# A change to a kernel

A Trainium2 kernel in raw Bass. Each change is traced through the code before it is run; then its result is given, and at the end why.

## The inputs

From the reference program:

~~~python
D_MODEL = 1024
BATCH = 1
SEQ = 512
DEPTH = 2
PLE_DIM = 256
N_EVEN = (DEPTH + 1) // 2
N_ODD = DEPTH // 2
RG_WIDTH = 512
RG_BLOCKS = 8
RG_BLOCK = RG_WIDTH // RG_BLOCKS
RG_CONV = 4
RG_C = 8.0
ML_HEADS = 4
ML_HEAD_DIM = 128
ML_WIDTH = ML_HEADS * ML_HEAD_DIM
ML_CONV = 4
ML_CHUNK = 64
HY_IN = 2 * RG_WIDTH + 4 * ML_WIDTH + 2 * ML_HEADS
HY_MIX = RG_WIDTH + ML_WIDTH
AT_HEADS = 16
AT_KV_HEADS = 4
AT_HEAD_DIM = 64
WINDOW = 128
ROPE_THETA = 10000.0
AT_QKV = (AT_HEADS + 2 * AT_KV_HEADS) * AT_HEAD_DIM
FF_DIM = 3 * D_MODEL
FF_CONV = 3
EPS = 1e-6
N_MIXERS = 4
MACARON_W = 0.5
D_FF = 2816
ROPE_BASE = 10000.0
REL_BUCKETS = 32
REL_MAX_DIST = 128
MLA_HEADS = 16
MLA_Q_RANK = 384
MLA_KV_RANK = 256
MLA_NOPE = 64
MLA_ROPE = 32
MLA_V = 64
MLA_Q_BLOCK = 128
RWKV_HEAD = 64
RWKV_HEADS = D_MODEL // RWKV_HEAD
RWKV_DECAY_LORA = 64
RWKV_A_LORA = 64
RWKV_GATE_LORA = 160
RWKV_GN_EPS = 64e-5
MOBA_HEADS = 16
MOBA_HEAD_DIM = D_MODEL // MOBA_HEADS
MOBA_BLOCK = 256
def setup_inputs(seed=0):
    out = dict(first_inputs(seed))
    for name, value in second_inputs(seed + 1).items():
        if name != "x":
            out[name + "_2"] = value
    return out
def setup_inputs(seed=0):
    import zlib
    import numpy as np
    out = dict(_drawn_inputs(seed))
    spreads = {}
    factors = {'norm_ple': 4.528,
     'rg_b_a': 8.0,
     'rg_b_x': 8.0,
     'ml_conv_b': 6.232,
     'at_q_norm': 8.0,
     'at_k_norm': 8.0,
     'at_sinks': 4.555,
     'ff_conv_b': 3.777,
     'mla_q_norm_2': 8.0,
     'mla_kv_norm_2': 4.984,
     'rwkv_wd1_2': 5.166,
     'rwkv_wd2_2': 4.75,
     'rwkv_a0_2': 4.839,
     'rwkv_gn_w_2': 12.382,
     'rwkv_gn_b_2': 29.003,
     'rwkv_k_k_2': 2.773,
     'rwkv_r_k_2': 3.326}
    for name, (base, spread) in spreads.items():
        noise = np.random.default_rng([zlib.crc32(name.encode()), seed]).standard_normal(out[name].shape)
        drawn = base * np.exp(spread * noise) if base else spread * noise
        out[name] = jnp.asarray(drawn.astype(out[name].dtype))
    for name, factor in factors.items():
        out[name] = (out[name] * factor).astype(out[name].dtype)
    return out
~~~

## The kernel

This version passes the check below. Parts that the changes do not touch are left out, as marked.

~~~python
from contextlib import ExitStack
import numpy as np
import concourse.bass as bass
from concourse import mybir
F32 = mybir.dt.float32
I32 = mybir.dt.int32
ALU = mybir.AluOpType
ACT = mybir.ActivationFunctionType
AX = mybir.AxisListType.X
P = 128
T = 512
NB = T // P
# ... lines 13 to 15 left out
GROUPS = 24
# ... lines 17 to 94 left out
def stream():
    tiles, place, skipped, plain = [], {}, 0, None
    for name, _, _, blocks in STAGES:
# ... lines 98 to 123 left out
        else:
            order = range(blocks)
            if name == "hy_in":
                order = [b for first, n_blocks in HY_PARTS.values() for b in range(first, first + n_blocks)]
# ... lines 128 to 131 left out
            if name == "rw_in":
                order = [b for first, n_blocks in RW_PARTS.values() for b in range(first, first + n_blocks)]
# ... lines 134 to 168 left out
    return sum(what is None for what, _ in STREAM[:n + 1])
# ... lines 170 to 181 left out
def up_parts(ff):
    first = [(p, what) for what in ("P1", "P2") for p in range(2)]
    first += [(0, what) for what in ("P3", "P5", "P6", "P7", "P4")] + [(1, what) for what in PARTS[2:]]
    return first + [(p, what) for p in range(2, ff) for what in PARTS]
def sum_buffers():
    place, before, last, turn = {}, {}, {}, 0
# ... lines 188 to 241 left out
def ada_block(g):
    n, first = divmod(g, GROUPS)
    return AT[f"up{(1, 4)[n]}"][2] + n * FFN_BLOCKS + 48 * first + 24
# ... lines 245 to 257 left out
CONSTS = {"ident": 128, "pick": 4 * NB, "ones": 128, "halves": 128, "turn": 128, "turn_mla": 128, "upto": 128,
          "before_t": 128, "level5": 128, "centre": 128, "heads": 64, "of_heads": 256, "sel": 512, "band": 256, "causal": 128}
# ... lines 260 to 264 left out
def constants():
# ... lines 266 to 280 left out
    c["level5"] = ((i[:, None] >> 5) % 2 == 1) * ((i[None, :] >> 5) == (i[:, None] >> 5) - 1) * 1.0
# ... lines 282 to 298 left out
def build(nc, io):
    with ExitStack() as ctx:
# ... lines 301 to 303 left out
        def S(name):
            if name not in names:
                names[name] = ctx.enter_context(nc.semaphore(name))
            return names[name]
        X = sb("residual", DB, T)
        H = sb("normed", DB, T)
# ... lines 310 to 316 left out
        D = sb("area_d", 10, T)
        RW = D[:, 0:5, :]
# ... lines 319 to 326 left out
        SC = D[:, 5:8, :].rearrange("p a t -> p (a t)")
        SA = D[:, 8:10, :]
# ... lines 329 to 331 left out
        def const(name, j=0, n=P):
            return C[:, CAT[name] + j * n:CAT[name] + (j + 1) * n]
        product_full, small_full = S("product_full"), S("small_full")
# ... lines 335 to 338 left out
        def sbank(s):
            return bank[4 + s % 4]
# ... lines 341 to 344 left out
        def sfull(eng, s):
            eng.wait_ge(small_full, s + 1)
# ... lines 347 to 377 left out
        def sums_of(name, p):
            x = (D[:, 5:9, :], B[:, 20:24, :], D[:, 0:4, :])[SUM_BUFFER[name, p]]
            return x.rearrange("p s (i c) -> p s i c", c=P)
        HALF = T // 2
        b_halves = B.rearrange("p a (e t) -> p (a e) t", t=HALF)
        tm_halves = TM.rearrange("p a (e t) -> p (a e) t", t=HALF)
        d_halves = D.rearrange("p a (e t) -> p (a e) t", t=HALF)
        h_halves = H.rearrange("p a (e t) -> p (a e) t", t=HALF)
        half0, half1 = slice(0, HALF), slice(HALF, T)
# ... lines 387 to 396 left out
        def z_of(p):
            return D[:, p % 2, :]
        GATE, UPPER = D[:, 2, :], D[:, 3, :]
        def upper_of(p):
            return D[:, 3 + p % 2, :]
# ... lines 402 to 433 left out
        def ada_sum(g):
            early, late = (B[:, 12, :], B[:, 13, :], D[:, 9, :], GV), (SQ[:, 0, :], SQ[:, 1, :], RB, EX)
            n = g % GROUPS
            x = (D[:, 4, :], EX, B[:, 12, :], B[:, 13, :])[n - 20] if n >= 20 else (late if n // 4 % 2 else early)[n % 4]
# ... lines 438 to 464 left out
        def at_probs(v):
            return (TM if v % 8 < 4 else D)[:, v % 4, :]
# ... lines 467 to 473 left out
        def gn_small(what, j):
            return AT["rw_g"][1] + {"sum": 0, "spread": 1}[what] + j
        def gn_gate(j):
            return AT["rw_g"][0] + j
        def at_block(j):
            return 8 + j if j < 2 else j - 2
        def at_in_small(what, b):
            s = AT["at_in"][1]
            return s + ((2 * b - 1 if b else 0) if what == "sum" else 2 * b + 2 - (b == 9))
        MLAG = 3
        def mla_query(r, part=0):
            return AT["mla_q"][0] + 3 * r + part
        def mla_scores(u):
            return bank[4 + u % 4]
        def mla_turned(u):
            return bank[u % 2]
        MLA_MASK = D[:, 4, :]
        def mla_output(w):
            return bank[2 + w % 2][:, 0:P]
        def mla_probs(v):
            return (TM if v % 8 < 4 else D)[:, v % 4, 0:(v // 2 % NB + 1) * P]
        def mla_columns(what, w):
            o = 8 * ("max", "sum", "one").index(what) + 2 * (w % 4)
            return SM[:, o:o + 2]
        STEPS = [(c, g) for c in range(NB) for g in range(4)]
        HEAD = 64
        low_scratch = nc.dram_tensor("low_scratch", (P, 64 * P), F32).ap()
        inverse_scratch = nc.dram_tensor("inverse_scratch", (2, 2, P, 1024), F32).ap()
        def rw_in(what, j=0):
            return AT["rw_in"][0] + RW_PRODUCTS[what] + (2 * j if what in ("w2", "a2") else j)
        def rw_in_small(what, j):
            return AT["rw_in"][1] + {"spread": 0, "low": 8, "bonus": 40}[what] + j
        def mixed_with(what, k):
            place = ("k", "w1", "a1", "g", "v", "r").index(what)
            return 3 * DB + 2 * k + place - 1 if what in ("a1", "g") else DB * (place + 1) + k + 1
        def first_mixed(k, half):
            return DB * half + k + 1
        KEY_SUMS, KEY_NORM = bank[4][:, 0:64], D[:, 9, 416:480]
        def chunk(c):
            return slice(c * P, (c + 1) * P)
        def by_head(x):
            return x.rearrange("p (e t) -> p e t", t=P)
        def staging(n):
            return D[:, 3 + n % 2, :]
        small_blocks = [D[:, 5:7, :].rearrange("p a t -> p (a t)"), D[:, 0:2, :].rearrange("p a t -> p (a t)")]
        inverses = [D[:, 7:9, :].rearrange("p a t -> p (a t)"), SQ.rearrange("p a t -> p (a t)")]
        rank_one = D[:, 9, 0:256]
        columns_of = D[:, 9, 256:512]
        MIDDLE, MINUS_MIDDLE, BEFORE, FROM_START, ENDS = \
            (columns_of[:, 32 * n:32 * n + 32].rearrange("p (j c) -> p j c", c=NB) for n in range(5))
        CARRY = SM[:, 0:32].rearrange("p (j c) -> p j c", c=NB)
# ... lines 525 to 532 stand in the diff
        TO_Y = [[H[:, 3 * q + 1 + half, :] for half in range(2)] for q in range(2)]
        flat = D[:, 6:9, :].rearrange("p a t -> p (a t)")
        TOK = [flat[:, 768 * q:768 * q + 768].rearrange("p (b t) -> p b t", t=P) for q in range(2)]
        Z = D[:, 5, 256:512].rearrange("p (z v) -> p z v", v=HEAD)
        U = D[:, 9, 256:512].rearrange("p (e v) -> p e v", v=HEAD)
        START = [D[:, 0, 256 * q:256 * q + 256].rearrange("p (b t) -> p b t", t=P) for q in range(2)]
        STATE = RB[:, :].rearrange("p (j v) -> p j v", v=HEAD)
        RW_SMALL, RW_PRODUCT = {}, {}
        for i in range(-1, 16):
            for what, step in (("low32", i + 1), ("z", i), ("inv32", i + 1), ("inv32_t", i + 1), ("u", i),
                               ("low64", i + 1), ("state", i if i < 12 else -1), ("inv64_t", i + 1),
                               ("sum", i if i < 15 else -1)):
                if 0 <= step < 16:
                    RW_SMALL[what, step] = AT["rw"][1] + len(RW_SMALL)
            for what, step in (("to_z0", i + 1), ("to_z1", i + 1), ("to_y0", i + 1), ("to_y1", i + 1), ("y", i),
                               ("values", i + 1), ("keys", i + 1 if i + 1 < 12 else -1)):
                if 0 <= step < 16:
                    RW_PRODUCT[what, step] = AT["rw"][0] + len(RW_PRODUCT)
        RW_SMALL["sum", 15] = gn_small("sum", 0)
        block = ctx.enter_context(nc.Block())
        @block.sync
        def _(sp):
            for k in range(DB):
                sp.dma_start(X[:, k, :], X_T[k * P:(k + 1) * P, :]).then_inc(S(f"x_landed{k}"), 16)
            sp.dma_start(C[:, 0:EARLY], io["constants"][:, 0:EARLY]).then_inc(S("first_constants_landed"), 16)
            tiles = io["weights"]
            rw_tile = PLACE[AT["rw_in"][2] + RW_PARTS["k"][0]][0]
            def gather_low(g):
                for q in range(2):
                    sp.wait_ge(S(f"low_stored{q}"), 32 * (g + 1))
                if g == 2:
                    full(sp, rw_in("a2", 7))
                for b in range(4):
                    source = low_scratch[32 * b:32 * b + 32, 16 * g * P:16 * (g + 1) * P]\
                        .rearrange("s (q t) -> q s t", t=P)[:, :, 32 * b:32 * b + 32]
                    first = 32 * b + 16 * (g % 2)
                    sp.dma_start(small_blocks[g // 2][first:first + 16, :].rearrange("q (s t) -> q s t", t=32), source)\
                        .then_inc(S(f"blocks_gathered{g // 2}"), 16)
            def store_inverses(h):
                sp.wait_ge(S("inverted"), 2 * h + 2)
                sp.dma_start(inverse_scratch[h, 0], inverses[h]).then_inc(S("inverse_stored"), 16)
                sp.dma_start(inverse_scratch[h, 1], small_blocks[h]).then_inc(S("inverse_stored"), 16)
                sp.wait_ge(S("inverse_stored"), 32 * (h + 1))
            def load_step(i):
                c, g = STEPS[i]
                if i < 2:
                    sp.wait_ge(S("blocks_cleared"), 1)
                    for q in range(2):
                        sp.wait_ge(S(f"low_stored{q}"), 16 * 8)
                else:
                    sdone(sp, RW_SMALL["inv32_t", i - 2])
                    sfull(sp, RW_SMALL["low64", i - 2])
                for n, into in ((0, D32), (1, D32T)):
                    for b in range(4):
                        first = 32 * b + 16 * (g % 2) + 4 * c
                        source = inverse_scratch[g // 2, n, first:first + 4, :].rearrange("e (t s) -> t e s", s=32)
                        rows = slice(32 * b, 32 * b + 32)
                        sp.dma_start(by_head(into[i % 2])[rows, :, rows], source).then_inc(S(f"step_landed{i % 2}"), 16)
                n = NB * g + c
                sp.dma_start(LOW_T[i % 2], low_scratch[:, n * T:(n + 1) * T]).then_inc(S(f"step_landed{i % 2}"), 16)
            for n, (_, _) in enumerate(STREAM):
# ... lines 594 to 615 left out
                for at, k, tile, place, *quarter in pieces(n):
                    lower = n == rw_tile + 6 and at == 8
                    rows, of = (slice(64, P), slice(0, 64)) if lower else (slice(0, P), slice(0, P))
                    for r in quarter:
                        rows, of = slice(32 * r, 32 * r + 32), slice(0, 32)
# ... lines 621 to 628 left out
        def _(po):
# ... lines 630 to 636 left out
            for h in range(4):
                for j in range(NB):
                    po.wait_ge(S("ml_exp"), 4 * h + j + 1)
                    w = B[:, 12 + 4 * (h % 2) + j, j * P:(j + 1) * P]
                    po.tensor_tensor(w, w, const("upto"), ALU.mult).then_inc(S("ml_masked"), 1)
# ... lines 642 to 749 left out
        def _(pe):
            at = {"m": 0, "s": 0, "w": 0, "free_inc": 0, "tiles": []}
            def mm(out, lhsT, rhs, start, stop, inc=None):
                i = pe.matmul(out, lhsT, rhs, start=start, stop=stop)
                if inc is not None:
                    i.then_inc(inc, 1)
                elif at["free_inc"]:
                    i.then_inc(tile_used, at["free_inc"])
                    at["free_inc"] = 0
# ... lines 759 to 792 left out
            def fill(out, *widths):
                for n in widths:
                    pe.matmul(out[:, 0:n], const("ident"), C[:, CAT["sel"]:CAT["sel"] + n], start=True, stop=True)
# ... lines 796 to 801 left out
            def norm_sum():
                begin("norm0")
                for k, x in ((5, RB[:, :]), (6, SQ[:, 0, :]), (7, SQ[:, 1, :])):
# ... lines 805 to 808 left out
                    for t in range(NB):
                        mm(norm_bank[:, 0:NB], x[:, t * P:(t + 1) * P], const("pick", t, NB), k == 5 and t == 0,
                           k == 7 and t == NB - 1, S("norm_summed") if k == 7 and t == NB - 1 else None)
                pe.wait_ge(S("rstd_ready"), 1)
                for t in range(NB):
                    mm(norm_bank[:, t * P:(t + 1) * P], RSTD[:, t:t + 1].to_broadcast([P, P]), const("ident"), True, True,
                       S("rstd_spread") if t == NB - 1 else None)
            def half_sum(n, half):
                if half == 0:
                    pe.wait_ge(small_done[3], at["s"] // 4)
                    pe.wait_ge(S("half_added"), n)
                    mm(half_bank(n, 0)[:, half0], const("ones"), RB[:, half0], True, False)
                    pe.wait_ge(S("half_squares"), 4 * (n - 1) + 2)
                    slot = x_order(n).index(last_halves(n)[1][0]) % 2
                    mm(half_bank(n, 0)[:, half0], const("ones"), SQ[:, slot, half0], False, True, S("norm_summed"))
# ... lines 824 to 829 left out
                for x in range(3):
# ... lines 831 to 834 left out
                    for e in range(2):
# ... lines 836 to 838 left out
                        mm(out, source, const("pick", t, NB)[:, 2 * half:2 * half + 2], x == 0 and e == 0, last,
                           S("norm_summed") if last else None)
            def half_spread(n, half):
                pe.wait_ge(S("rstd_ready"), of_norm(n) + half + 1)
                assert half
                for t in (2, 3):
                    mm(half_bank(n, half)[:, t * P:(t + 1) * P], RSTD[:, t:t + 1].to_broadcast([P, P]), const("ident"),
# ... lines 846 to 878 left out
            def project_in(n, rhs, first, stride=DB):
# ... lines 880 to 882 left out
                for half, cols in enumerate((half0, half1)):
                    for j in range(2):
                        for k in range(DB):
                            if half == 0:
                                first(j, k)
# ... lines 888 to 913 left out
            def ada_batch(b):
# ... lines 915 to 917 left out
                for e in range(4):
                    mm(bank[7][32 * e:32 * e + 32, 0:3 * P], const("ones")[:, 0:32], ada_sum(4 * b + e), True, True,
                       S("ada_moved") if e == 3 else None)
            def ada_turn(b):
                pe.wait_ge(S("ada_copied"), b + 1)
                for j in range(3):
                    i = pe.transpose(bank[7][:, j * P:(j + 1) * P], ada_rows(b)[:, j * P:(j + 1) * P], const("ident"))
# ... lines 925 to 1022 left out
            def ple(n):
# ... lines 1024 to 1039 left out
                for j, half in last_halves(n + 1):
# ... lines 1041 to 1043 left out
                    for rhs, kb, first in ((H, DB, 0), (PT, 2, DB)):
                        m = product()
                        for k in range(kb):
                            if rhs is H and half and j == 6 and k == 6:
                                half_sum(n + 1, 0)
                            mm(pbank(m)[:, cols], kept(w0 + 10 * j + first + k), rhs[:, k, cols], k == 0, k == kb - 1,
# ... lines 1050 to 1062 left out
            for j in range(12):
                project(h, DB, normed() if j == 0 else settled)
                if j == 5:
                    pe.wait_ge(S("constants_landed"), 16)
                    pe.wait_ge(S("rg_blocks_landed"), 16)
                    for r in range(4):
                        pe.wait_ge(S("conv_done"), r + 1)
                        for g in range(2):
                            s = small()
                            mm(sbank(s)[:, :], B[:, g, r * P:(r + 1) * P], B[:, 4 + r, :], True, True, small_full)
# ... lines 1073 to 1078 left out
            def gate_columns():
                pe.wait_ge(S("gate_rows"), 2)
                s = small()
                for t in range(NB):
                    i = pe.transpose(sbank(s)[:, 4 * t:4 * t + 4], A[0:4, 20, t * P:(t + 1) * P], const("ident")[0:4, 0:4])
                i.then_inc(small_full, 1)
            def gate_row(row):
                for hd in range(4):
                    s = small()
                    mm(sbank(s)[:, :], C[0:4, CAT["sel"] + hd * P:CAT["sel"] + (hd + 1) * P],
                       A[0:4, row, :], True, True, small_full)
            def scores(hd):
                for j in range(NB):
                    s = small()
                    mm(sbank(s)[:, j * P:], A[:, 4 + hd, j * P:(j + 1) * P], A[:, hd, j * P:], True, True, small_full)
            def sums(hd):
                for what in range(2):
                    s = small()
                    for j in range(NB):
# ... lines 1098 to 1100 left out
                        mm(sbank(s)[:, j * P:], A[:, 16 + j, hd * P:(hd + 1) * P] if what == 0 else const("ones"),
                           B[:, 12 + 4 * (hd % 2) + j, j * P:], j == 0, j == NB - 1, small_full if j == NB - 1 else None)
            def square_sum(hd):
                s = small()
                pe.wait_ge(S("ml_square"), hd + 1)
                mm(sbank(s)[:, :], const("ones"), SQ[:, hd % 2, :], True, True, small_full)
# ... lines 1107 to 1150 left out
            def square_sum(j):
                s = small()
                pe.wait_ge(S("at_square"), j + 1)
                mm(sbank(s)[:, :], const("halves"), SQ[:, j % 2, :], True, True, small_full)
            def turn(j):
                s = small()
                pe.wait_ge(S("at_scaled"), j + 1)
                mm(sbank(s)[:, :], const("turn"), A[:, at_block(j), :], True, True, small_full)
# ... lines 1159 to 1201 left out
            for w in range(16 + LAG + 1):
                if w < 16:
                    n, g = w // 4, w % 4
                    keys = slice((n - 1) * P, (n + 1) * P) if n else slice(0, P)
                    ms = [product(), product()]
                    for e in range(2):
                        for half in range(2):
                            rows = slice(64 * half, 64 * half + 64)
# ... lines 1210 to 1213 left out
                if 0 <= w - LAG < 16:
                    for v in (2 * (w - LAG), 2 * (w - LAG) + 1):
                        s = small()
                        pe.wait_ge(S("at_probs"), v + 1)
                        for e in range(2):
                            for b in range(0 if v >= 8 else 1, 2):
                                i = pe.transpose(sbank(s)[:, (2 * e + b) * P:(2 * e + b + 1) * P],
                                                 at_probs(v)[:, (2 * e + b) * P:(2 * e + b + 1) * P], const("ident"))
                        i.then_inc(small_full, 1)
                if w >= LAG + 1:
# ... lines 1224 to 1228 left out
                    for b in range(0 if n else 1, 2):
                        t = n - 1 + b
                        values = A[:, 12 + t // 2, t % 2 * 256 + 64 * g:t % 2 * 256 + 64 * g + 64]
                        for half in range(2):
                            turned = B[:, 12 + (2 * q + half) % 4, :].rearrange("p (e b t) -> p b e t", b=2, t=P)
                            out = sbank(ss[half])[64 * half:64 * half + 64, 0:256].rearrange("p (e t) -> p e t", t=P)
                            mm(out, values, turned[:, b], b == (0 if n else 1), b == 1, small_full if b == 1 else None)
# ... lines 1236 to 1250 left out
            for j0, n in ((0, 3), (3, 2)):
                s = small()
                for j in range(n):
                    pe.wait_ge(S("mla_square"), j0 + j + 1)
                    mm(sbank(s)[:, :], const("ones"), SQ[:, (j0 + j) % 2, :], j == 0, j == n - 1,
                       small_full if j == n - 1 else S("mla_square_used"))
            s = small()
            done(pe, AT["mla_in"][0] + 5)
            mm(sbank(s)[:, :], const("turn_mla"), B[:, 21, :], True, True, small_full)
# ... lines 1260 to 1262 left out
            def query_parts(first, heads, cols):
                m, rows = product(), P // heads
                for k in range(3):
                    if first == 0 and heads == 4:
                        pe.wait_ge(S("mla_normed"), k + 1)
                    for e in range(heads):
                        mm(pbank(m)[rows * e:rows * e + rows, :], kept(w0 + 3 * (first + e) + k)[:, cols], B[:, 16 + k, :],
                           k == 0, k == 2, product_full if k == 2 and e == heads - 1 else None)
            for r in range(5):
                if r < 4:
                    query_parts(4 * r, 4, slice(64, 96))
                    query_parts(4 * r, 2, slice(0, 64))
                    query_parts(4 * r + 2, 2, slice(0, 64))
                    leave_for(w0 + 12 * (r + 1))
                if r >= 1:
                    s = small()
                    done(pe, mla_query(r - 1))
                    mm(sbank(s)[:, :], const("turn_mla"), H[:, r - 1, :], True, True, small_full)
# ... lines 1281 to 1295 left out
            for w in range(8 * NB + MLAG + 1):
# ... lines 1297 to 1304 left out
                if 0 <= w - MLAG < 8 * NB:
                    for v in (2 * (w - MLAG), 2 * (w - MLAG) + 1):
# ... lines 1307 to 1309 left out
                        for b in range(v // 2 % NB + 1):
                            i = pe.transpose(mla_turned(v)[:, b * P:(b + 1) * P], mla_probs(v)[:, b * P:(b + 1) * P],
                                             const("ident"))
# ... lines 1313 to 1343 left out
            def key_square(j):
                pe.wait_ge(S("kk_square"), j + 1)
                for t in range(NB):
                    mm(KEY_SUMS[:, 16 * t + 2 * j:16 * t + 2 * j + 2], SQ[:, j % 2, t * P:(t + 1) * P],
                       const("halves")[:, 0:P:64], True, True, S("key_summed") if t == NB - 1 else None)
            def spread(j):
                s = small()
                pe.wait_ge(S("key_widened"), j + 1)
                for t in range(NB):
                    mm(sbank(s)[:, t * P:(t + 1) * P], SQ[:, j % 2, t * P:(t + 1) * P],
                       const("ident"), True, True, small_full if t == NB - 1 else None)
            def bonus(j):
                s = small()
                pe.wait_ge(S("bonus_product"), j + 1)
                mm(sbank(s)[:, :], const("halves"), B[:, 16 + j, :], True, True, small_full)
            def low_product(g, c):
# ... lines 1360 to 1362 left out
                for b in range(2):
                    for half in range(2):
                        rows, j = slice(64 * half, 64 * half + 64), 2 * g + b
                        mm(sbank(ss[half])[:, b * P:(b + 1) * P], B[rows, 8 + j, chunk(c)], B[rows, j, chunk(c)],
                           True, True, small_full if b else None)
            at["w"] = w0 + RW_PARTS["k"][0]
            leave_all()
            ms = [product() for j in range(4)]
            for half, cols in enumerate((half0, half1)):
                for k in range(DB):
                    pe.wait_ge(S("mixed"), first_mixed(k, half))
                    for j in range(4):
                        mm(pbank(ms[j])[:, cols], kept(at["w"] + DB * j + k), A[:, k, cols], k == 0, k == DB - 1,
                           product_full if half and k == DB - 1 else None)
                    if half == 0 and k == 1:
                        half_sum(10, 1)
                    if half == 0 and k == 3:
                        half_spread(10, 1)
            at["w"] = w0 + RW_PARTS["k"][0] + 4 * DB
            for j in range(4, DB):
                project(lambda k: A[:, k, :], DB, settled)
                for i in ((0, 1), (2, 3), (4,), (5,))[j - 4]:
                    key_square(i)
            ms = [product(), product()]
            for k in range(DB):
                for half, (what, x) in enumerate((("w1", A[:, 16 + k, :]), ("a1", B[:, 16 + k, :]))):
                    pe.wait_ge(S("mixed"), mixed_with(what, k))
                    at["w"] = w0 + RW_PARTS[what][0] + k
                    mm(pbank(ms[half])[64 * half:64 * half + 64, :], weight()[:, 0:64], x, k == 0, k == DB - 1,
                       product_full if k == DB - 1 else None)
            key_square(6)
            key_square(7)
            rw_project(5, lambda k: B[:, 8 + k, :], 2, lambda j: None)
            done(pe, rw_in("w1"))
            done(pe, rw_in("a1"))
            for j in range(8):
                ms = [product(), product()]
                for half, what in enumerate(("w2", "a2")):
                    rows = slice(64 * half, 64 * half + 64)
                    at["w"] = w0 + RW_PARTS[what][0] + j
                    mm(pbank(ms[half])[:, :], weight()[rows, :], D[rows, 0, :], True, True, product_full)
                spread(j)
            at["w"] = w0 + RW_PARTS["v"][0]
            for j in range(8):
                m = product()
                for k in range(DB):
                    if j == 0:
                        pe.wait_ge(S("mixed"), mixed_with("v", k))
                    mm(pbank(m)[:, :], weight(), A[:, k, :], k == 0, k == DB - 1, product_full if k == DB - 1 else None)
                    if k % 2 and j in LOW_BESIDE:
                        low_product(LOW_BESIDE[j], k // 2)
            rw_project(0, lambda k: H[:, k - 1, :] if k else RB[:, :], 8, lambda j: bonus(j - 2) if j >= 2 else None)
            bonus(6)
            bonus(7)
            at["w"] = AT["rw"][2]
            begin("rw")
            def low32(i):
# ... lines 1420 to 1442 stand in the diff
                sdone(pe, RW_SMALL["low64", i])
                sdone(pe, RW_SMALL["inv32_t", i])
                for e in range(4):
                    mm(sbank(s)[0:64, 64 * e:64 * e + 64], LOW64[:, e, :], INVERSE_T[i % 2][64:128, e * P + 64:(e + 1) * P],
                       True, True, small_full if e == 3 else None)
            def to_z(i):
                c, g = STEPS[i]
                ms = [product(), product()]
                for b in range(2):
                    for half in range(2):
                        rows, j = slice(64 * half, 64 * half + 64), 2 * g + b
                        mm(pbank(ms[half])[:, b * P:(b + 1) * P], A[rows, 8 + j, chunk(c)], B[rows, j, chunk(c)], True, True,
                           product_full if b else None)
            def to_y(i):
                c, g = STEPS[i]
                ms = [product(), product()]
                if c == 0:
                    done(pe, rw_in("r", 2 * g))
                    done(pe, rw_in("r", 2 * g + 1))
                for n, left in enumerate((B, A)):
                    for b in range(2):
                        for half in range(2):
                            rows, j, o = slice(64 * half, 64 * half + 64), 2 * g + b, (2 * n + b) * P
                            mm(pbank(ms[half])[:, o:o + P], left[rows, 8 + j, chunk(c)], A[rows, j, chunk(c)], True, True,
                               product_full if n and b else None)
            def token_values(i):
                c, g = STEPS[i]
                m = product()
                for b in range(2):
                    mm(pbank(m)[:, b * P:(b + 1) * P], A[:, 16 + 2 * g + b, chunk(c)], const("centre"), True, True,
                       product_full if b else None)
            def token_keys(i):
                c, g = STEPS[i]
                m = product()
                for n, x in enumerate((B, A)):
                    for b in range(2):
                        q = 2 * n + b
                        t = pe.transpose(pbank(m)[:, q * P:(q + 1) * P], x[:, 8 + 2 * g + b, chunk(c)], const("ident"))
                t.then_inc(product_full, 1)
            def z(i):
                c, g = STEPS[i]
                tok = TOK[i % 2]
                s = small()
                if c:
                    pe.wait_ge(S("rw_start"), 2 * (i - 3))
                done(pe, RW_PRODUCT["to_z0", i])
                done(pe, RW_PRODUCT["to_z1", i])
                done(pe, RW_PRODUCT["values", i])
                for b in range(2):
                    if c:
                        mm(sbank(s)[:, b * P:(b + 1) * P], B[:, 2 * g + b, chunk(c)], START[i % 2][:, b, :], True, False)
                    for half in range(2):
                        e = 2 * half + b
                        o = b * P + 64 * half
                        mm(sbank(s)[:, o:o + 64], VALUES_TO_Z[i % 2][:, e * P:(e + 1) * P], tok[:, 4 + b, 64 * half:64 * half + 64],
                           c == 0, c == 0 or half == 1, small_full if b and half else None)
            def u(i):
# ... lines 1500 to 1502 left out
                for e in range(4):
                    mm(sbank(s)[:, 64 * e:64 * e + 64], INVERSE_T[i % 2][:, e * P:(e + 1) * P], Z[:, 2 * (e % 2) + e // 2, :],
                       True, True, small_full if e == 3 else None)
            def y(i):
# ... lines 1507 to 1511 left out
                for b in range(2):
                    q = slice(b * P, (b + 1) * P)
                    if c:
                        mm(pbank(m)[:, q], START[i % 2][:, b, :], A[:, 2 * g + b, chunk(c)], True, False)
                    for half in range(2):
                        e, rows = 2 * half + b, slice(64 * half, 64 * half + 64)
# ... lines 1518 to 1523 left out
            def state(i):
# ... lines 1525 to 1527 left out
                halves = slice(0, 64), slice(64, P)
                for b in range(2):
                    for half, rows in enumerate(halves):
                        mm(sbank(s)[rows, 64 * b:64 * b + 64], tok[:, b, rows], U[:, 2 * half + b, :], True, False)
                    for half, rows in enumerate(halves):
                        mm(sbank(s)[rows, 64 * b:64 * b + 64], tok[:, 2 + b, rows], tok[:, 4 + b, rows], False, True,
                           small_full if half and b else None)
            def square_sum(i):
                s = small()
                pe.wait_ge(S("gn_square"), i + 1)
                for b in range(2):
                    j = 2 * STEPS[i][1] + b
                    rows = slice(32 * (j % 4), 32 * (j % 4) + 32)
                    mm(sbank(s)[rows, 0:P], const("heads", j // 4, 32), SQY[:, b, :], True, True, small_full if b else None)
# ... lines 1542 to 1572 left out
            def gates(h, between):
# ... lines 1574 to 1583 left out
                for r in range(4):
                    rows = slice(32 * r, 32 * r + 32)
                    mm(pbank(ms[r])[:, :], w[rows, :], PT[rows, 1, :], False, True, product_full)
            def spreads(h):
                ss = [small() for r in range(4)]
                pe.wait_ge(S("gn_rstd"), 2)
                for r in range(4):
                    rows = slice(32 * r, 32 * r + 32)
                    mm(sbank(ss[r])[:, :], const("of_heads", h)[rows, :], GV[rows, :], True, True, small_full)
# ... lines 1593 to 1609 left out
        def _(act):
# ... lines 1611 to 1619 left out
            def stook(i, s):
                i.then_inc(small_done[s % 4], 1)
# ... lines 1622 to 1645 left out
            def shifted(n, half, first, last):
                if n in MODULATED:
                    cols = (half0, half1)[half]
                    for i in range(first, last):
# ... lines 1650 to 1660 left out
            def norm(n, first=0):
                for i in range(first, 6):
# ... lines 1663 to 1779 left out
            for j in range(4):
                for g, name in enumerate(("rg_b_a", "rg_b_x")):
                    s = hy_small("rg", 2 * j + g)
                    sfull(act, s)
                    stook(a(B[:, 8 + 4 * g + j, :], sbank(s)[:, :], ACT.Sigmoid, bias=vec(name, j)), s)
# ... lines 1785 to 1815 left out
            def magnitude(hd):
                den = hy_small("sums", hd, 1)
                sfull(act, den)
                stook(a(TM[:, 0, :], sbank(den)[:, :], ACT.Abs), den)
# ... lines 1820 to 1822 left out
            def root(hd):
# ... lines 1824 to 1827 left out
                stook(a(TM[:, 1, :], sbank(s)[:, :], ACT.Sqrt, scale=1 / 128, bias=vec("eps", 0)), s)
            act.wait_ge(S("rg_scanned"), 1)
            for j in range(8):
                s = hy_small("rows", j)
                sfull(act, s)
                if j < 4:
                    stook(a(B[:, 4 + j, :], sbank(s)[:, :], ACT.Identity), s)
                else:
                    stook(a(B[:, 4 + j, :], sbank(s)[:, :], ACT.Exp, scale=-1.0), s)
# ... lines 1837 to 1870 left out
            for j in range(10):
# ... lines 1872 to 1881 left out
                stook(a(RB[:, :], sbank(s)[:, :], ACT.Sqrt, scale=1 / 64, bias=vec("eps", 0)), s)
            for w in range(16 + LAG - 1):
# ... lines 1884 to 1886 left out
                for half in range(2):
# ... lines 1888 to 1893 left out
                    if w >= LAG - 1:
# ... lines 1895 to 1901 left out
                        stook(a(out, turned, ACT.Identity), s)
# ... lines 1903 to 1931 left out
            for j, width in ((0, 384), (1, 256)):
                sfull(act, s0 + j)
                stook(a(TM[:, j, :], sbank(s0 + j)[:, :], ACT.Sqrt, scale=1 / width, bias=vec("eps", 0)), s0 + j)
# ... lines 1935 to 1979 left out
            for what, rows, func in (("w1", slice(0, 64), ACT.Tanh), ("a1", slice(64, P), ACT.Identity)):
                m = rw_in(what)
                full(act, m)
                took(a(D[rows, 0, :], pbank(m)[rows, :], func), m)
# ... lines 1984 to 1992 left out
            for j in range(DB):
                for what, first, name in (("w2", 16, "rwkv_w0"), ("a2", 8, "rwkv_a0")):
                    m = rw_in(what, j)
                    full(act, m)
                    took(a(B[:, first + j, :], pbank(m)[:, :], ACT.Sigmoid, bias=vec(name, j)), m)
# ... lines 1998 to 2008 left out
            def copy_low(g, c):
# ... lines 2010 to 2012 left out
                for half in range(2):
                    s = rw_in_small("low", 2 * n + half)
                    sfull(act, s)
                    stook(a(staging(n)[:, 256 * half:256 * half + 256], sbank(s)[:, 0:256], ACT.Identity), s)
# ... lines 2017 to 2041 left out
            def start(i):
                act.wait_ge(S("rw_carried"), i - 3)
                g = STEPS[i][1]
                for half in range(2):
                    rows = slice(64 * half, 64 * half + 64)
                    a(START[i % 2][rows, :, 64 * half:64 * half + 64], STATE[rows, 2 * g:2 * g + 2, :], ACT.Identity)\
                        .then_inc(S("rw_start"), 1)
            def token_major_copies(i):
# ... lines 2050 to 2052 left out
                if i < 12:
                    m = RW_PRODUCT["keys", i]
                    full(act, m)
                    took(a(TOK[i % 2][:, 0:4, :], by_head(pbank(m)[:, :]), ACT.Identity), m)
            def low64_copy(i):
# ... lines 2058 to 2061 left out
                stook(a(LOW64, sbank(s)[64:128, 0:256].rearrange("p (e t) -> p e t", t=64), ACT.Identity), s)
# ... lines 2063 to 2067 left out
            for i, (c, g) in enumerate(STEPS):
                s = RW_SMALL["z", i]
                sfull(act, s)
                stook(a(Z, sbank(s)[:, 0:256].rearrange("p (z v) -> p z v", v=HEAD), ACT.Identity), s)
# ... lines 2072 to 2078 left out
                if i == 15:
                    a(SM[:, 62:63], vec("gn_eps", 0), ACT.Sqrt)
                    act.wait_ge(S("gn_sum"), 12)
                    gn_root(slice(0, 3 * P))
# ... lines 2083 to 2097 left out
            gn_root(slice(3 * P, T))
# ... lines 2099 to 2104 left out
        def _(dve):
# ... lines 2106 to 2115 left out
            def stook(i, s):
                i.then_inc(small_done[s % 4], 1)
# ... lines 2118 to 2124 left out
            def gain(n, k):
                if n in MODULATED:
                    return GS[:, 8 * (n - 6) + k, :]
                name, first = {1: ("norm_ffn", 0), 2: ("norm_ple", 0), 3: ("norm_mix", 8), 4: ("norm_ffn", 8),
                               5: ("norm_ple", 8), 12: ("final_g", 0)}[n]
                return vec(name, first + k)
# ... lines 2131 to 2134 left out
            def half_scaled(n, half, first, last):
# ... lines 2136 to 2141 left out
                for k in norm_order(n, half)[first:last]:
# ... lines 2143 to 2194 left out
            def up_gelu(n, layer):
# ... lines 2196 to 2245 left out
                first_sums(slice(0, 5))
                taps(FF1 - 1)
                first_sums(slice(5, 10))
                gated(FF1 - 1)
                every = slice(0, 12)
                first_sums(slice(10, 12)).then_inc(sem, 1)
# ... lines 2252 to 2255 left out
                for i in (slice(0, 4), slice(4, 12)):
# ... lines 2257 to 2315 left out
            def add_out(n, sub=None):
# ... lines 2317 to 2324 left out
                for k in range(6):
                    add(m0 + k, k, slice(0, T))
# ... lines 2327 to 2450 left out
            stook(dve.tensor_copy(SM[:, 32:48], sbank(s)[:, 0:16]), s)
# ... lines 2452 to 2465 left out
            def weighted(hd):
                for j in range(NB):
# ... lines 2468 to 2471 left out
                    stook(stt(w, sbank(s)[:, j * P:], float(128 ** -0.5), w, ALU.mult, ALU.mult), s)
            def divided(hd):
# ... lines 2474 to 2479 left out
                stook(tt(A[:, hd, :], sbank(num)[:, :], TM[:, 0, :], ALU.mult), num)
# ... lines 2481 to 2534 left out
            for j in range(10 + 1):
# ... lines 2536 to 2541 left out
                if j >= 1:
# ... lines 2543 to 2545 left out
                    stook(tt(TM[:, 2 + b % 2, :], sbank(s)[:, :], B[:, 0, :], ALU.mult), s)
# ... lines 2547 to 2557 left out
            for w in range(16 + LAG + 1):
# ... lines 2559 to 2582 left out
                if w >= LAG + 1:
                    q = w - LAG - 1
                    n, g = q // 4, q % 4
                    for half in range(2):
                        s = at_small("output", 2 * q + half)
                        sfull(dve, s)
                        rows = slice(64 * half, 64 * half + 64)
                        stook(dve.tensor_copy(B[rows, 4 + 2 * g:6 + 2 * g, n * P:(n + 1) * P],
# ... lines 2591 to 2673 left out
            stook(tt(TM[64:96, 2, :], sbank(s0 + 2)[64:96, :], sin, ALU.mult), s0 + 2)
# ... lines 2675 to 2682 left out
            for r in range(5):
                for p in range(2 if r < 4 else 0):
                    odd_head(mla_query(r, 1 + p), 2 * r + p + 1, A[0:64, 4 * r + 2 * p + 1, :])
                if r:
# ... lines 2687 to 2690 left out
                    stook(tt(t, sbank(s)[:, :], B[:, 23, :], ALU.mult), s)
                    own(tt(q, q, B[:, 22, :], ALU.mult))
                    sdone(dve, s)
                    for e in range(4):
                        rows = slice(32 * e, 32 * e + 32)
# ... lines 2696 to 2708 left out
            own(dve.tensor_copy(MLA_MASK[:, 3 * P:T], const("causal")))
# ... lines 2710 to 2738 left out
            def first_mix(k, half):
                b, cols, first = A[:, k, :], (half0, half1)[half], HALF if half else 1
                dve.wait_ge(S("normed_ready"), normed_count(10, k, half))
                own(ts(b[:, cols], H[:, k, cols], SM[:, 8 + k:9 + k], None, ALU.mult))
                stt(b[:, first:cols.stop], H[:, k, first - 1:cols.stop - 1], vec("rwkv_mu", 8 + k), b[:, first:cols.stop],
# ... lines 2744 to 2771 left out
            def unit_key(j):
                s = rw_in_small("spread", j)
                sfull(dve, s)
                stook(tt(B[:, j, :], B[:, j, :], sbank(s)[:, :], ALU.mult), s)
                sdone(dve, s)
            def summed(j):
                done(dve, rw_in("w2", j))
                d = B[:, 16 + j, :].rearrange("p (c t) -> p c t", t=P)
                for c in range(NB):
                    i = dve.tensor_tensor_scan(d[:, c, :], const("ones"), d[:, c, :], 0.0, ALU.mult, ALU.add)
# ... lines 2782 to 2786 left out
                t = TM[:, 2, :]
                own(ts(t, B[:, 8 + j, :], -1.0, vec("rwkv_k_a", j), ALU.add, ALU.mult))
                own(stt(A[:, 8 + j, :], t, 1.0, A[:, 8 + j, :], ALU.add, ALU.mult))
                own(tt(B[:, 8 + j, :], B[:, 8 + j, :], B[:, j, :], ALU.mult))
            def scaled(j):
                dve.wait_ge(S("rw_decays"), j + 1)
                key_, grow = (x.rearrange("p (c t) -> p c t", t=P) for x in (B[:, j, :], B[:, 16 + j, :]))
                stt(key_[:, :, 1:P], key_[:, :, 1:P], -1.0, grow[:, :, 0:P - 1], ALU.mult, ALU.mult)
                stt(key_[:, :, 0], key_[:, :, 0], -1.0, BEFORE[:, j, :], ALU.mult, ALU.mult)
                dve.tensor_copy(ENDS[:, j, :], grow[:, :, P - 1])
                tt(A[:, 8 + j, :], A[:, 8 + j, :], TM[:, j % 2, :], ALU.mult)
                tt(B[:, 8 + j, :], B[:, 8 + j, :], TM[:, j % 2, :], ALU.mult).then_inc(S("rw_scaled"), 1)
            for j in range(5):
                unit_key(j)
                summed(j)
                prepared(j)
            scaled(0)
            scaled(1)
            for j in range(5, DB):
                unit_key(j)
            for j in range(5, DB):
                summed(j)
                prepared(j)
                scaled(2 * j - 8)
                scaled(2 * j - 7)
            dve.wait_ge(S("rw_scaled"), DB)
            dve.memset(TM[:, :, :], 0.0).then_inc(S("blocks_cleared"), 1)
            for k in range(DB):
                if k:
                    dve.wait_ge(S("mixed"), 6 * DB + k)
                mix(0, k, H[:, k - 1, :] if k else RB[:, :])
            own(tt(CARRY[:, :, 1:NB], ENDS[:, :, 0:NB - 1], FROM_START[:, :, 1:NB], ALU.mult))
            def bonus(j):
                s = rw_in_small("bonus", j)
                sfull(dve, s)
                stook(tt(B[:, 16 + j, :], sbank(s)[:, :], A[:, 16 + j, :], ALU.mult), s)
            for j in range(DB):
                m = rw_in("r", j)
                full(dve, m)
                i = tt(A[:, j, :], pbank(m)[:, :], B[:, 16 + j, :], ALU.mult)
                took(i, m)
                done(dve, m)
                stt(B[:, 16 + j, :], A[:, j, :], vec("rwkv_r_k", j), A[:, 8 + j, :], ALU.mult, ALU.mult)\
                    .then_inc(S("bonus_product"), 1)
                if j >= 2:
                    bonus(j - 2)
            bonus(6)
            bonus(7)
            def each(m):
                return m.unsqueeze(1).to_broadcast([P, 4, P])
# ... lines 2837 to 2851 stand in the diff
                stook(dve.tensor_copy(by_head(INVERSE_T[i % 2])[0:64, :, 64:128],
                                      sbank(s)[0:64, 0:256].rearrange("p (e t) -> p e t", t=64)), s)
            def to_z(i):
                for half in range(2):
                    m = RW_PRODUCT[f"to_z{half}", i]
                    full(dve, m)
                    took(tt(by_head(VALUES_TO_Z[i % 2])[:, 2 * half:2 * half + 2, :], by_head(pbank(m)[:, 0:256]),
                            const("before_t").unsqueeze(1).to_broadcast([P, 2, P]), ALU.mult), m)
            def to_y(i):
                for half in range(2):
                    m = RW_PRODUCT[f"to_y{half}", i]
                    full(dve, m)
                    took(tt(by_head(TO_Y[i % 2][half]), by_head(pbank(m)[:, :]), each(const("upto")), ALU.mult), m)
            def carry(i):
                c, g = STEPS[i]
                sdone(dve, RW_SMALL["state", i - 4])
                for b in range(2):
                    st = ts(STATE[:, 2 * g + b, :], STATE[:, 2 * g + b, :], CARRY[:, 2 * g + b, c:c + 1], None, ALU.mult)
                st.then_inc(S("rw_carried"), 1)
            def group_sum(i):
                c, g = STEPS[i]
                s = RW_SMALL["sum", i]
                rows = slice(64 * (g % 2), 64 * (g % 2) + 64)
                v, part = GV[rows, chunk(c)], sbank(s)[rows, 0:P]
                sfull(dve, s)
                if g >= 2:
                    dve.wait_ge(S("gn_sum"), i - 1)
                (tt(v, v, part, ALU.add) if g >= 2 else dve.tensor_copy(v, part)).then_inc(S("gn_sum"), 1)
                dve.wait_ge(S("gn_sum"), i + 1)
                dve.memset(SM[:, 61:62], 0.0).then_inc(small_done[s % 4], 1)
            low32(0)
            to_z(0)
            inverse32(0)
            to_y(0)
            inverse64(0)
            for i, (c, g) in enumerate(STEPS):
                more = i + 1 < 16
                if i == 2:
                    dve.wait_ge(S("inverse_stored"), 64)
                    for x in START:
                        own(dve.memset(x, 0.0))
                if more:
                    if STEPS[i + 1][0]:
                        carry(i + 1)
                    low32(i + 1)
                    to_z(i + 1)
                    inverse32(i + 1)
                s = RW_SMALL["u", i]
                sfull(dve, s)
                stook(dve.tensor_copy(U, sbank(s)[:, 0:256].rearrange("p (e v) -> p e v", v=HEAD)), s)
                if more:
                    to_y(i + 1)
                if i < 12:
# ... lines 2905 to 2913 left out
                    stook(i_, s)
# ... lines 2915 to 3068 left out
~~~

## The check

Each version is built for the chip and then run in the instruction-level simulator with its race detector on. The run must end, and the outputs must be finite and agree with the reference within bounds. A version can fail by a data race, a semaphore race, a deadlock, NaN or inf, wrong values, a read of memory that it has not written, or a refusal by the build. The simulator fills memory that was never written with NaN and refuses most reads of bytes that still belong to an earlier tile. The race detector takes semaphore waits and drains, with what follows from them, as order. Queue order serves between TensorE's matmuls and transposes, except in the row-tile case below; on another engine it does not order a compute instruction's write after an earlier compute instruction's read, whatever the distance. It also counts as data races, when nothing orders them, two engines on one PSUM bank and 32-partition quadrant, reads included; two matmuls from different row tiles of one tiling mode into one bank and quadrant; and two Pool instructions in which different Q7 cores both read or both write the same 16 partitions, the cores being counted from each operand's start partition. A wait on an engine's compute instruction covers its earlier compute instructions. Most reads of SBUF or PSUM bytes last written under another tensor's name are refused, padding included.

## Change 1, to the kernel above

~~~diff
--- before.py
+++ after.py
@@ -525,8 +525,7 @@
         D32 = [TM[:, 0, :], TM[:, 2, :]]
         D32T = [TM[:, 1, :], TM[:, 3, :]]
         LOW_T = [D[:, 3, :], D[:, 4, :]]
-        LOW32 = D[:, 2, :]
-        D64 = D[0:64, 5, 0:256].rearrange("p (e t) -> p e t", t=64)
+        LOW32 = D[:, 2, 0:P]
         LOW64 = D[64:128, 5, 0:256].rearrange("p (e t) -> p e t", t=64)
         INVERSE_T = [H[:, 6, :], H[:, 7, :]]
         VALUES_TO_Z = [H[:, 3 * q, :] for q in range(2)]
@@ -1420,23 +1419,27 @@
                 s = small()
                 pe.wait_ge(S(f"step_landed{i % 2}"), 144 * (i // 2 + 1))
                 for e in range(4):
-                    q = slice(e * P, (e + 1) * P)
-                    mm(sbank(s)[:, q], LOW_T[i % 2][:, q], D32[i % 2][:, q], True, True, small_full if e == 3 else None)
+                    for h in (0, 64):
+                        first, o = slice(h, h + 32), e * P + h
+                        mm(sbank(s)[h + 32:h + 64, 32 * e:32 * e + 32], LOW_T[i % 2][first, o + 32:o + 64],
+                           D32[i % 2][first, o:o + 32], True, True, small_full if e == 3 and h else None)
             def inverse32(i):
                 sdone(pe, RW_SMALL["low32", i])
                 s = small()
                 for e in range(4):
-                    mm(sbank(s)[0:64, 64 * e:64 * e + 64], D32T[i % 2][0:64, e * P:e * P + 64], LOW32[0:64, e * P:e * P + 64],
-                       True, True, small_full if e == 3 else None)
+                    mm(sbank(s)[32:64, 32 * e:32 * e + 32], D32T[i % 2][32:64, e * P + 32:e * P + 64],
+                       LOW32[32:64, 32 * e:32 * e + 32], True, True, small_full if e == 3 else None)
                 s = small()
                 for e in range(4):
-                    q = slice(e * P, (e + 1) * P)
-                    mm(sbank(s)[:, q], LOW32[:, q], D32T[i % 2][:, q], True, True, small_full if e == 3 else None)
+                    for h in (0, 64):
+                        second, o = slice(h + 32, h + 64), e * P + h + 32
+                        mm(sbank(s)[h:h + 32, 32 * e:32 * e + 32], LOW32[second, 32 * e:32 * e + 32],
+                           D32T[i % 2][second, o:o + 32], True, True, small_full if e == 3 and h else None)
             def low64(i):
                 s = small()
                 sdone(pe, RW_SMALL["inv32", i])
                 for e in range(4):
-                    mm(sbank(s)[64:128, 64 * e:64 * e + 64], LOW_T[i % 2][0:64, e * P + 64:(e + 1) * P], D64[:, e, :],
+                    mm(sbank(s)[64:128, 64 * e:64 * e + 64], LOW_T[i % 2][0:64, e * P + 64:(e + 1) * P], D32[i % 2][0:64, e * P:e * P + 64],
                        True, True, small_full if e == 3 else None)
             def inverse64(i):
                 s = small()
@@ -2837,15 +2840,19 @@
             def low32(i):
                 s = RW_SMALL["low32", i]
                 sfull(dve, s)
-                stook(tt(by_head(LOW32), by_head(sbank(s)[:, :]), each(const("level5")), ALU.mult), s)
+                dve.tensor_copy(LOW32[32:64, :], sbank(s)[32:64, 0:P])
+                stook(dve.tensor_copy(LOW32[96:P, :], sbank(s)[96:P, 0:P]), s)
+                dve.tensor_copy(INVERSE_T[i % 2], D32T[i % 2])
             def inverse32(i):
                 s = RW_SMALL["inv32", i]
                 sfull(dve, s)
-                stook(tt(D64, by_head(D32[i % 2])[0:64, :, 0:64], sbank(s)[0:64, 0:256].rearrange("p (e t) -> p e t", t=64),
-                         ALU.add), s)
+                by_32 = sbank(s)[:, 0:P].rearrange("p (e t) -> p e t", t=32)
+                stook(dve.tensor_copy(by_head(D32[i % 2])[32:64, :, 0:32], by_32[32:64]), s)
                 s = RW_SMALL["inv32_t", i]
                 sfull(dve, s)
-                stook(tt(INVERSE_T[i % 2], D32T[i % 2], sbank(s)[:, :], ALU.add), s)
+                by_32 = sbank(s)[:, 0:P].rearrange("p (e t) -> p e t", t=32)
+                dve.tensor_copy(by_head(INVERSE_T[i % 2])[0:32, :, 32:64], by_32[0:32])
+                stook(dve.tensor_copy(by_head(INVERSE_T[i % 2])[64:96, :, 96:P], by_32[64:96]), s)
             def inverse64(i):
                 s = RW_SMALL["inv64_t", i]
                 sfull(dve, s)
~~~

### Trace

1. Hunks in order.
   - Names: `LOW32` shrinks to `D[:, 2, 0:P]`. `D64` (D slot 5, rows 0:64) goes away.
   - PE `low32`: 8 matmuls with K=32 instead of 4 with K=128, output in columns 32e of one small bank, quadrants 1 and 3.
   - PE `inverse32`: first group K=32 into quadrant 1; second group into quadrants 0 and 2.
   - PE `low64`: rhs becomes `D32[i % 2][0:64, e * P:e * P + 64]`.
   - DVE `low32`: two PSUM copies into LOW32, then a third copy, all of `D32T[i % 2]` into `INVERSE_T[i % 2]`.
   - DVE `inverse32`: copies blocks into D32 in place, then two blocks into INVERSE_T. Semaphore names and increments per slot are kept.

2. PE `low32`: is the arithmetic kept? For h=0, lhsT is rows 0:32, columns o+32:o+64, rhs is D32 rows 0:32, columns o:o+32. D32 is block diagonal in 32s: the loads fill `[rows, :, rows]` only, and `dve.memset(TM[:, :, :], 0.0)` clears the rest. So the old product at rows 32:64, columns 0:32 of a head needed only those rows. The level5 mask kept exactly the blocks (1,0) and (3,2). h=64 gives (3,2). Equal.

3. Row tiles: e=0,h=0 uses row tile 0 and output partitions 32:64; h=64 uses row tile 64 and partitions 96:128. Both go to one bank, but different quadrants. The conflict rule is per bank and quadrant, so no clash. In `inverse32` the first group has one row tile, 32. The second has rows 32:64 into 0:32 and rows 96:128 into 64:96, again one row tile per quadrant. The increment sits on the last matmul (e=3, h=64), and the Trainium skill's TensorE page says matmuls complete in program order. One increment per slot, as before.

4. LOW32: who writes what PE reads? PE reads rows 32:64 and 96:128, columns 32e to 32e+32, up to 128. DVE writes `LOW32[32:64, :]` and `LOW32[96:P, :]` from quadrants 1 and 3, columns 0:128, all written by the eight matmuls. The `stook` is on the second copy, and a wait covers earlier instructions, so `sdone(pe, RW_SMALL["low32", i])` covers both. Rewriting at i+1 follows `sfull` of low32 i+1, which PE signals after its inverse32(i) reads. Ordered.

5. D32 in place: DVE writes rows 32:64, columns 0:32 of each head, after `sfull` on inv32. PE `low32(i)` read rows 0:32 and 64:96 earlier in PE order. PE `low64` waits `sdone(pe, RW_SMALL["inv32", i])`, then reads rows 0:64: diagonal blocks, new (1,0), zero (0,1). That equals the old D64. The reload at step i+2 waits `sdone` inv32_t(i) and `sfull` low64(i), which cover the DVE write and copy, and the PE read. The DMA leaves block (1,0) stale, but low32(i+2) does not read that block and it is rewritten before low64. Closed.

6. INVERSE_T copy against older readers: low32(i+1) writes `INVERSE_T[(i+1) % 2]`, last read by PE u(i-1) and inverse64(i-1). DVE passed `sfull` on u(i-1) in the previous trip. Ordered. Its source D32T was waited for by PE (`144 * (i // 2 + 1)`, nine DMAs of 16) before the low32 matmuls whose `small_full` DVE waits on. Ordered.

7. INVERSE_T copy against the later DVE writes. `dve.tensor_copy(INVERSE_T[i % 2], D32T[i % 2])` writes all 128 partitions and 512 columns. In `inverse32(i)`, `dve.tensor_copy(by_head(INVERSE_T[i % 2])[0:32, :, 32:64], ...)` writes bytes that the copy also wrote, likewise rows 64:96, columns 96:128. Is the second write ordered after the first by a wait? The copy carries no increment and stands after the `stook` of low32. So PE's `sdone` on low32 covers the two LOW32 copies, not this one.

8. Does another chain cover it? DVE between them, first trip: low32(0), copy, to_z(0), `sfull` inv32, D32 copy with `stook` inv32, `sfull` inv32_t, block write. The D32 copy's `stook` comes after the big copy, so anyone waiting on it would cover that copy. Up to `inverse64` of the first trip, PE waits for it only in `low64`, after issuing the inv32_t matmuls. So `sfull` inv32_t does not carry it. The `took` of to_z is also after the copy.

9. Who could wait on that `took`? PE `z(i)` waits `done` on to_z of step i, not i+1. The bank reuse: products go round with seven per step, and y(i) is four after to_z0(i+1); y needs U, after u(i), whose slot follows inv32_t(i+1).

10. Small bank reuse in a middle trip, slots k=low32(i+1), k+1=z(i), k+2=inv32, k+3=inv32_t: `small()` for k+3 needs slot k-1, sum(i-1), which is released by DVE before low32(i+1) in its queue. For i+1=1 slot inv32_t(1) needs inv64_t(0), likewise earlier. The PE main loop body is left out, but slot numbering fixes the small order. No printed wait covers the copy.

11. Does DVE queue order serve instead? By the check, queue order serves between TensorE's matmuls and transposes, except in the row-tile case; order elsewhere comes from waits and drains. The skill's VectorE page says the per-op drain is not a visibility fence. The surrounding code waits at long distance even on its own engine: `dve.wait_ge(S("gn_sum"), i - 1)` before adding to GV, `sdone(dve, RW_SMALL["state", i - 4])` in carry, and `dve.wait_ge(S("rw_scaled"), DB)` before the memset. The copy here has neither `own` nor an increment. So two DVE writes to the same SBUF bytes stand unordered, at every step i. What remains uncertain is whether the detector accepts write after write on one queue several instructions apart; the check names only the read-then-write case outright.

12. PE's readers: `inverse64` waits `sdone` inv32_t, whose instruction is behind the big copy and both block writes, so reads are covered. inverse64's DVE write at `[0:64, :, 64:128]` follows a PE matmul that waited inv32_t, so it is ordered after the copy. Only the two block writes are exposed.

13. Operands: PSUM copies start at 0, 32, 64 and 96, all fp32, one PSUM input each; matmul bases are at 0, 32, 64 and 96. `each` is still used by to_y. Nothing for the build to refuse.

14. Weighing: arithmetic, banks, counts and reloads hold. The one fault is the unwaited overwrite of INVERSE_T in DVE `inverse32`, present from step 0. The forecast is a data race there; the residual chance of a pass rests on queue order being accepted for it.

Verdict before the run: it fails with a data race (chance of passing: 23 in 100).

### Result

The version failed with a data race.

~~~text
RaceCondition: Single-core race (core 0)
WRITE(normed) without proper synchronization with prior op WRITE(normed) which is DVE instruction #3099, but this WRITE is only synchronized with DVE instructions through #3098.
Prior Instruction I-25653 : DVE TensorCopy out=[dt.float32@normed_set+3072:[[4096, 128], [1, 512]]] in=[dt.float32@temporary_set+512:[[2048, 128], [1, 512]]] 
Current Instruction I-25661 : DVE TensorCopy wait:S[small_full]>=187 out=[dt.float32@normed_set+3104:[[4096, 32], [128, 4], [1, 32]]] in=[dt.float32@bank6_set:[[512, 32], [1, 128]]] 
~~~

## Trying a fix

Step 7 found it. DVE #3099, I-25653, is the unmarked whole copy into `INVERSE_T` (offset 3072, H slot 6, an even step). I-25661 is the block write at offset 3104, whose `small_full` wait at 187 reaches only #3098, the `stook` copy into `LOW32`.

~~~diff
--- before.py
+++ after.py
@@ -2841,7 +2841,7 @@
                 s = RW_SMALL["low32", i]
                 sfull(dve, s)
+                dve.tensor_copy(INVERSE_T[i % 2], D32T[i % 2])
                 dve.tensor_copy(LOW32[32:64, :], sbank(s)[32:64, 0:P])
                 stook(dve.tensor_copy(LOW32[96:P, :], sbank(s)[96:P, 0:P]), s)
-                dve.tensor_copy(INVERSE_T[i % 2], D32T[i % 2])
             def inverse32(i):
                 s = RW_SMALL["inv32", i]
~~~

The `stook` copy now stands behind the whole copy. PE waits for it before the matmuls of `inverse32`, so their `small_full` carries the whole copy to both block writes. The copy still follows `sfull` of low32, which covers the landed `D32T` and older PE readers of `INVERSE_T`. No count, space or release changes. The remaining risk is a later fault that the first hid, likely only in lines left out, so a pass is expected. Chance of passing: 91 in 100.

The patched version passed the check.

The run confirms that the order was the fault and that moving one line closes it. The patch cures it with no new semaphore. It gives up an overlap: PE's `inverse32` matmuls now start only after the whole copy, which could run beside them before. The forecast's doubt about left-out lines found nothing in this check. The patched version was not run on a chip.

## Why change 1 failed

The deciding rule comes from the check and the message: VectorE queue order alone does not order two writes to the same bytes, so a wait or an explicit drain has to reach the earlier one. Before the change `INVERSE_T` got `D32T` plus the product in one add, so the pair did not exist.

Chip harm is unclear: the Trainium skill's VectorE page measures stale same-engine reads, removed by one intervening op. Here other DVE ops intervene.

The trace in hindsight. Steps 7 and 8 decided it, and both hold on that point. Step 9's "seven per step" is false as a general count: `keys` stops at step 11, so i = 11 to 14 add six products, i = -1 adds six and i = 15 adds one. Step 6's "last read by PE u(i-1)" has no such step for the first two copies, and the trace does not close those; the patched version passed with the copy even earlier in the queue. Step 10's "released by DVE before low32(i+1)" rests on left-out lines for `sum`, as does the "only" in step 8's "only in `low64`"; step 8's DVE order is printed. The result settles step 11's doubt: the detector rejects this write after write on one queue. The message shows only the first block write, at an even step; "at every step i" is not run.

To carry over. When one masked or added write is split into a full copy plus later block overwrites on VectorE, check that a wait or an explicit drain reaches the copy, the wait through the copy's own increment or one on a compute instruction behind it. An increment on the instruction just before it does not cover it.
